# A change to a kernel

A Trainium2 kernel in Tile for eight cores. Each change is traced through the code before it is run; then its result is given, and at the end why.

## The inputs

From the reference program:

~~~python
D_MODEL = 1024
BATCH = 1
SEQ = 512
DEPTH = 1
PLE_DIM = 256
MOBA_HEADS = 8
MOBA_HEAD_DIM = D_MODEL // 16
MOBA_WIDTH = MOBA_HEADS * MOBA_HEAD_DIM
MOBA_BLOCK = 256
MOBA_TOPK = 3
MOBA_Q_CHUNK = 64
RET_HEADS = 4
RET_HEAD_DIM = D_MODEL // 8
RET_WIDTH = RET_HEADS * RET_HEAD_DIM
RET_CHUNK = 256
MIX_WIDTH = MOBA_WIDTH + RET_WIDTH
IN_PROJ_WIDTH = 3 * MOBA_WIDTH + 4 * RET_WIDTH
SEQ_PAD_MULTIPLE = 256
D_FF = 2816
CONV_WIDTH = 3
RMS_EPS = 1e-6
GN_EPS = 1e-5
kernel_name = "hymba_moba_retnet_convffn_ple"
_drawn_inputs = setup_float32
def setup_float32(seed: int = 0) -> dict:
    key = jax.random.key(0)
    ks = jax.random.split(key, 17)
    f32 = jnp.float32
    def nrm(k, shape, scale):
        return jax.random.normal(k, shape, f32) * scale
    def gain(k, shape):
        return 1.0 + 0.02 * jax.random.normal(k, shape, f32)
    return {
        "x": nrm(ks[0], (BATCH, SEQ, D_MODEL), 1.0),
        "p": nrm(ks[1], (DEPTH, BATCH, SEQ, PLE_DIM), 1.0),
        "attn_norm": gain(ks[2], (DEPTH, D_MODEL)),
        "w_in": nrm(ks[3], (DEPTH, D_MODEL, IN_PROJ_WIDTH), D_MODEL ** -0.5),
        "ret_norm": gain(ks[4], (DEPTH, RET_WIDTH)),
        "w_out": nrm(ks[5], (DEPTH, MIX_WIDTH, D_MODEL), MIX_WIDTH ** -0.5),
        "ffn_norm": gain(ks[6], (DEPTH, D_MODEL)),
        "w_up": nrm(ks[7], (DEPTH, D_MODEL, D_FF), D_MODEL ** -0.5),
        "w_gate": nrm(ks[8], (DEPTH, D_MODEL, D_FF), D_MODEL ** -0.5),
        "conv_w": nrm(ks[9], (DEPTH, CONV_WIDTH, D_FF), CONV_WIDTH ** -0.5),
        "conv_b": nrm(ks[10], (DEPTH, D_FF), 0.01),
        "w_down": nrm(ks[11], (DEPTH, D_FF, D_MODEL), D_FF ** -0.5),
        "ple_norm": gain(ks[12], (DEPTH, D_MODEL)),
        "w_ple": nrm(ks[13], (DEPTH, PLE_DIM, D_MODEL), PLE_DIM ** -0.5),
        "w_ple_gate": nrm(ks[14], (DEPTH, D_MODEL, D_MODEL), D_MODEL ** -0.5),
        "final_norm": gain(ks[15], (D_MODEL,)),
    }
def setup_float32(seed=0):
    import zlib
    import numpy as np
    out = dict(_drawn_inputs(seed))
    spreads = {}
    factors = {'attn_norm': 3.098,
     'ret_norm': 7.192,
     'ffn_norm': 10.718,
     'conv_b': 31.787,
     'ple_norm': 200.0,
     'final_norm': 23.374,
     'p': 6.569,
     'w_ple': 6.536,
     'w_ple_gate': 8.0}
    for name, (base, spread) in spreads.items():
        noise = np.random.default_rng([zlib.crc32(name.encode()), seed]).standard_normal(out[name].shape)
        drawn = base * np.exp(spread * noise) if base else spread * noise
        out[name] = __import__('jax').numpy.asarray(drawn.astype(out[name].dtype))
    for name, factor in factors.items():
        out[name] = (out[name] * factor).astype(out[name].dtype)
    return out
def setup_inputs():
    return {k: jnp.asarray(v).astype(jnp.bfloat16) for k, v in setup_float32(0).items()}
~~~

## The kernel

This version passes the check below.

~~~python
import math
import numpy as np
from concourse import mybir, bass
ALL = ("core_a", "core_b", "hbm")
F32, F16, BF = mybir.dt.float32, mybir.dt.float16, mybir.dt.bfloat16
I32 = mybir.dt.int32
ACT = mybir.ActivationFunctionType
ALU = mybir.AluOpType
AX = mybir.AxisListType
ENG = mybir.EngineType
S, D, NC = 512, 1024, 8
NH = 2
T = S // NH
RC = T // NC
NR = NH * RC
FF = 2816 // NC
MT = ((0, 128), (128, 128), (256, 96))
GROUP = [list(range(8))]
def input_shard_spec():
    return {
        "w_out": (None, None, ALL),
        "w_up": (None, None, ALL),
        "w_gate": (None, None, ALL),
        "w_down": (None, ALL, None),
        "conv_w": (None, None, ALL),
        "conv_b": (None, ALL),
    }
def kernel(tc, ins, outs):
    nc = tc.nc
    V, A, G, PE, SP = nc.vector, nc.scalar, nc.gpsimd, nc.tensor, nc.sync
    out = outs[0]
    x = ins["x"][0]
    w_in = ins["w_in"][0]
    head = np.zeros((8, 128, 2), np.float32)
    for c in range(8):
        head[c, :, 0] = 2.0 ** -(c + 1)
        head[c, :, 1] = math.log1p(-(2.0 ** (-5 - c // 2)))
    head_d = nc.inline_tensor(head, name="head_consts")
    stack = []
    def enter(cm):
        stack.append(cm)
        return cm.__enter__()
    sb = enter(tc.tile_pool(name="sb", bufs=1))
    wk = enter(tc.tile_pool(name="wk", bufs=2))
    pq = enter(tc.tile_pool(name="pq", bufs=8, space=bass.MemoryType.PSUM))
    def psum(shape, dt=F32):
        return pq.tile(shape, dt, name="p")
    pid = SP.partition_id()
    enter(tc.manual_schedule(engines={ENG.PE, ENG.Activation, ENG.DVE, ENG.SP}))
    xx2 = [sb.tile([128, 2, D], BF, name=f"x{i}", tag=f"big{i}") for i in range(2)]
    xt = [xx2[i // 2][:, i % 2, :] for i in range(4)]
    A.preload_act_table_set("natural_log_exp_and_others")
    va = sb.tile([8, 128], BF, name="va")
    A.dma_start(out=va[:], in_=ins["attn_norm"][0].rearrange("(k p) -> k p", p=128))
    for i in range(4):
        (SP, A)[i // 2].dma_start(out=xt[i], in_=x[128 * i:128 * i + 128, :])
    vec = sb.tile([16, 128], BF, name="vec")
    for j, src in enumerate((ins["ple_norm"][0], ins["final_norm"])):
        A.dma_start(out=vec[8 * j:8 * j + 8, :], in_=src.rearrange("(k p) -> k p", p=128))
    headc = sb.tile([128, 2], F32, name="headc")
    SP.dma_start(out=headc[:], in_=head_d[bass.ds(pid, 1), :, :].rearrange("a p c -> (a p) c"))
    def wcols(dst, off, n):
        return SP.dma_start(out=dst, in_=w_in[:, bass.ds(off, n)].rearrange("(k p) c -> p k c", p=128))
    pair = (pid // 2) * 128
    own = pid * 64
    oth = (pid // 2) * 256 + 64 - pid * 64
    wmqk = sb.tile([128, 8, 128], BF, name="wmqk")
    wrqk = sb.tile([128, 8, 256], BF, name="wrqk")
    wv = sb.tile([128, 8, 256], BF, name="wv")
    wcols(wmqk[:, :, 0:64], own, 64)
    wcols(wmqk[:, :, 64:128], own + 512, 64)
    wcols(wrqk[:, :, 0:128], pair + 1536, 128)
    wcols(wrqk[:, :, 128:256], pair + 2048, 128)
    wcols(wv[:, :, 0:64], own + 1024, 64)
    wcols(wv[:, :, 64:128], own + 2560, 64)
    wcols(wv[:, :, 128:192], oth + 2560, 64)
    wcols(wv[:, :, 192:256], own + 3072, 64)
    gret = sb.tile([128, 1], BF, name="gret")
    SP.dma_start(out=gret[64:128, :], in_=ins["ret_norm"][0, bass.ds(own, 64)].rearrange("(p o) -> p o", o=1))
    fno = sb.tile([128, 1], BF, name="fno")
    SP.dma_start(out=fno[:], in_=ins["ffn_norm"][0, bass.ds(pid * 128, 128)].rearrange("(p o) -> p o", o=1))
    wo = sb.tile([128, 8, 128], BF, name="wo")
    for p0 in (0, 64):
        SP.dma_start(out=wo[p0:p0 + 64], in_=ins["w_out"][0, 8 * p0:8 * p0 + 512, :].rearrange("(r p) n -> p r n", p=64))
    xr = sb.tile([128, 4, 128], BF, name="xr")
    SP.dma_start(out=xr[:], in_=x[:, bass.ds(pid * 128, 128)].rearrange("(i p) c -> p i c", p=128))
    cvr = sb.tile([4, FF], BF, name="cvr")
    SP.dma_start(out=cvr[0:3, :], in_=ins["conv_w"][0])
    SP.dma_start(out=cvr[3:4, :], in_=ins["conv_b"][:, :])
    wu = sb.tile([128, 8, FF], BF, name="wu")
    wg = sb.tile([128, 8, FF], BF, name="wg")
    for q in range(2):
        SP.dma_start(out=wu[:, 4 * q:4 * q + 4, :],
                     in_=ins["w_up"][0, 512 * q:512 * q + 512, :].rearrange("(k p) c -> p k c", p=128))
    def sp_after(anchor, **kw):
        d = SP.dma_start(**kw)
        tc.add_manual_dep(d.ins, anchor.ins.name,
                          mybir.DependencyInfo(mybir.DependencyClass.Sync, mybir.DependencyReason.DATA),
                          reason="load order")
    def load_wg(anchor):
        for q in range(2):
            sp_after(anchor, out=wg[:, 4 * q:4 * q + 4, :],
                     in_=ins["w_gate"][0, 512 * q:512 * q + 512, :].rearrange("(k p) c -> p k c", p=128))
    wd = sb.tile([128, 3, D], BF, name="wd")
    po = sb.tile([NR, 256], BF, name="po")
    wp = sb.tile([128, 2, D], BF, name="wp")
    wpg = sb.tile([128, 8, D], BF, name="wpg")
    def load_rest(anchor):
        sp_after(anchor, out=wd[:, 0:2, :], in_=ins["w_down"][0, 0:256, :].rearrange("(k p) n -> p k n", p=128))
        sp_after(anchor, out=wd[0:96, 2, :], in_=ins["w_down"][0, 256:352, :])
        for h in range(NH):
            sp_after(anchor, out=po[RC * h:RC * h + RC, :], in_=ins["p"][0, 0, bass.ds(pid * RC + T * h, RC), :])
        sp_after(anchor, out=wp[:], in_=ins["w_ple"][0].rearrange("(k p) n -> p k n", p=128))
        for q in range(4):
            sp_after(anchor, out=wpg[:, 2 * q:2 * q + 2, :],
                     in_=ins["w_ple_gate"][0, 256 * q:256 * q + 256, :].rearrange("(k p) n -> p k n", p=128))
    wrm = sb.tile([128, 512], BF, name="wrm")
    V.memset(wrm[:], 0.0)
    ones16 = sb.tile([128, 128], F16, name="ones16")
    V.memset(ones16[:], 1.0)
    id16 = sb.tile([128, 128], F16, name="id16")
    G.affine_select(id16[:], ones16[:], [[-1, 128]], ALU.is_equal, 0.0, base=0, channel_multiplier=1)
    idb = sb.tile([128, 128], BF, name="idb")
    V.tensor_copy(idb[:], id16[:])
    onesb = sb.tile([128, 128], BF, name="onesb")
    V.memset(onesb[:], 1.0)
    cst = sb.tile([128, 5], F32, name="cst")
    V.memset(cst[:, 0:1], 1e-6)
    V.memset(cst[:, 1:2], 1e-5)
    V.memset(cst[:, 2:3], -0.5 * math.log(128.0))
    V.memset(cst[:, 3:5], -0.5)
    eps6, eps5, lns = cst[:, 0:1], cst[:, 1:2], cst[:, 2:3]
    diff = sb.tile([128, 512], F32, name="diff", tag="big2")
    G.iota(diff[:], [[1, 512]], base=0, channel_multiplier=-1, allow_small_or_imprecise_dtypes=True)
    ones32 = sb.tile([128, 128], F32, name="ones32")
    V.memset(ones32[:], 1.0)
    id32 = sb.tile([128, 128], F32, name="id32")
    V.tensor_copy(id32[:], id16[:])
    def warm(n, cols=512):
        ps = psum([128, 512])
        for _ in range(n):
            PE.matmul(ps[:, 0:cols], wrm[:, 0:128], wrm[:, 0:cols], start=True, stop=True)
    gT = sb.tile([128, 32], F32, name="gT")
    def load_gains():
        gps = psum([128, 8], BF)
        PE.transpose(gps[:], va[:], idb[0:8, 0:8])
        V.tensor_copy(gT[:, 0:8], gps[:])
    def load_gains2():
        gps = psum([128, 16], BF)
        PE.transpose(gps[:], vec[:], idb[0:16, 0:16])
        V.tensor_copy(gT[:, 16:32], gps[:])
    def gbc(j, n=RC):
        return gT[:, 8 * j:8 * j + 8].unsqueeze(2).to_broadcast([128, 8, n])
    decay = sb.tile([128, 512], F32, name="decay")
    alibi = sb.tile([128, 512], F16, name="alibi")
    def tables_act():
        dect = sb.tile([128, 512], F32, name="dect", tag="big3")
        A.activation(dect[:], diff[:], ACT.Exp, scale=headc[:, 1:2], bias=lns)
        G.affine_select(decay[:], dect[:], [[1, 512]], ALU.is_ge, 0.0, base=0, channel_multiplier=-1)
    def tables_dve():
        alt = sb.tile([128, 512], F16, name="alt")
        V.tensor_scalar(alt[:], diff[:], -384.0, headc[:, 0:1], ALU.add, ALU.mult)
        G.affine_select(alibi[:], alt[:], [[-1, 512]], ALU.is_ge, -60000.0, base=384, channel_multiplier=1)
    cw = sb.tile([128, 3, 4], F32, name="cw")
    def conv_consts():
        cps = psum([128, 3, 4], BF)
        for m, (c0, cn) in enumerate(MT):
            PE.transpose(cps[0:cn, m, :], cvr[:, c0:c0 + cn], idb[0:4, 0:4])
        V.tensor_copy(cw[:, 0:2, :], cps[:, 0:2, :])
        V.tensor_copy(cw[0:96, 2, :], cps[0:96, 2, :])
    hT = sb.tile([128, 8, S], F16, name="hT")
    rs1 = sb.tile([128, 4], F32, name="rs1")
    ss1 = sb.tile([128, 4], F32, name="ss1")
    def norm_sq(i, eng):
        junk = wk.tile([128, D], BF, name="junk")
        if eng is A:
            A.activation(junk[:], xt[i], ACT.Square, scale=1.0 / 32, accum_out=ss1[:, i:i + 1])
        else:
            V.scalar_tensor_tensor(junk[:], xt[i], 1.0 / D, xt[i], ALU.mult, ALU.mult,
                                   accum_out=ss1[:, i:i + 1])
    def norm_rs(i):
        A.activation(rs1[:, i:i + 1], ss1[:, i:i + 1], ACT.Ln, bias=eps6)
        A.activation(rs1[:, i:i + 1], rs1[:, i:i + 1], ACT.Exp, scale=-0.5)
    nps = {}
    ndg = {}
    def norm_dg(i):
        dg = sb.tile([128, 128], F16, name=f"dg{i}")
        A.activation(dg[:], id16[:], ACT.Copy, scale=rs1[:, i:i + 1])
        ndg[i] = dg
    def norm_mm(i):
        dg = ndg[i]
        for kk in range(2):
            ps = psum([128, 4, 128])
            for k in range(4):
                kc = 4 * kk + k
                PE.matmul(ps[:, k, :], xt[i][:, 128 * kc:128 * kc + 128], dg[:], start=True, stop=True)
            nps[i, kk] = ps
    def norm_ev(i, kk, eng):
        ps = nps[i, kk]
        if eng is V:
            V.tensor_tensor(hT[:, 4 * kk:4 * kk + 4, 128 * i:128 * i + 128], ps[:],
                            gT[:, 4 * kk:4 * kk + 4].unsqueeze(2).to_broadcast([128, 4, 128]), ALU.mult)
        else:
            for k in range(4 * kk, 4 * kk + 4):
                A.activation(hT[:, k, 128 * i:128 * i + 128], ps[:, k - 4 * kk, :], ACT.Copy, scale=gT[:, k:k + 1])
    xrT = sb.tile([128, S], F32, name="xrT")
    peT = sb.tile([128, 8, NR], F32, name="peT")
    fnf = sb.tile([128, 1], F32, name="fnf")
    def own_cols():
        ps = psum([128, 4, 128], BF)
        for i in range(4):
            PE.transpose(ps[:, i, :], xr[:, i, :], idb[:])
        A.activation(xrT[:], ps[:].rearrange("p i c -> p (i c)"), ACT.Copy)
        V.tensor_copy(fnf[:], fno[:])
    def ple_part():
        ps = psum([128, 2, NR], BF)
        for k in range(2):
            PE.transpose(ps[:, k, :], po[:, 128 * k:128 * k + 128], idb[0:NR, 0:NR])
        pT = sb.tile([128, 2, NR], BF, name="pT")
        V.tensor_copy(pT[:], ps[:])
        ps2 = psum([128, 8, NR])
        for m in range(8):
            for k in range(2):
                PE.matmul(ps2[:, m, :], wp[:, k, 128 * m:128 * m + 128], pT[:, k, :], start=(k == 0), stop=(k == 1))
        A.activation(peT[:], ps2[:], ACT.Copy, scale=0.5)
    qT = sb.tile([64, S], F16, name="qT")
    kT = sb.tile([64, S], F16, name="kT")
    rqT = sb.tile([128, S], F16, name="rqT")
    rkT = sb.tile([128, S], F16, name="rkT")
    vvh = [sb.tile([128, 2, 192], F16, name=f"vv{h}") for h in range(NH)]
    vv = [vvh[i // 2][:, i % 2, :] for i in range(4)]
    def hs(h):
        return slice(T * h, T * h + T)
    pqk, pr_, = {}, {}
    def qk_mm(h):
        ps = psum([128, T])
        for k in range(8):
            PE.matmul(ps[:], wmqk[:, k, :], hT[:, k, hs(h)], start=(k == 0), stop=(k == 7))
        pqk[h] = ps
    def qk_ev(h):
        A.activation(qT[:, hs(h)], pqk[h][0:64, :], ACT.Copy, scale=0.125)
        V.tensor_copy(kT[:, hs(h)], pqk[h][64:128, :])
    def r_mm(h, j):
        ps = psum([128, T])
        for k in range(8):
            PE.matmul(ps[:], wrqk[:, k, 128 * j:128 * j + 128], hT[:, k, hs(h)], start=(k == 0), stop=(k == 7))
        pr_[h, j] = ps
    def r_ev(h, j, eng):
        dst = (rqT, rkT)[j]
        if eng is A:
            A.activation(dst[:, hs(h)], pr_[h, j][:], ACT.Copy)
        else:
            V.tensor_copy(dst[:, hs(h)], pr_[h, j][:])
    pvs, sgs = {}, {}
    def v_mm(h):
        ps = psum([128, 2, 256])
        for ii in range(2):
            i = 2 * h + ii
            for k in range(8):
                PE.matmul(ps[:, ii, :], hT[:, k, 128 * i:128 * i + 128], wv[:, k, :], start=(k == 0), stop=(k == 7))
        pvs[h] = ps
    def v_ev(h):
        A.activation(vvh[h][:], pvs[h][:, :, 0:192], ACT.Copy)
    def g_act(h):
        e = sb.tile([128, 2, 64], F32, name=f"sge{h}")
        sgs[h] = e
        A.activation(e[:], pvs[h][:, :, 192:256], ACT.Exp, scale=-1.0)
        A.activation(e[:], e[:], ACT.Ln, bias=1.0)
        A.activation(e[:], e[:], ACT.Exp, scale=-1.0)
    def g_ev(h):
        V.tensor_tensor(sgs[h][:], sgs[h][:], pvs[h][:, :, 192:256], ALU.mult)
    mixT = [sb.tile([128, 8, RC], F16, name=f"mixT{h}") for h in range(NH)]
    def mixcols(h, p0, ii, n=128):
        return mixT[h][p0:p0 + 64].rearrange("p s r -> p (s r)")[:, 128 * ii:128 * ii + n]
    prs, dgl, ptp = {}, {}, {}
    scs, lls = {}, {}
    def sc_mm(i):
        n = 128 * (i + 1)
        sc = psum([128, 512])
        PE.matmul(sc[:, 0:n], id16[:], alibi[:, 384 - 128 * i:512], start=True, stop=False)
        PE.matmul(sc[:, 0:n], qT[:, 128 * i:128 * i + 128], kT[:, 0:n], start=False, stop=True)
        scs[i] = sc
    def sc_exp(i):
        n = 128 * (i + 1)
        sc = scs[i]
        nm = sb.tile([128, 1], F32, name=f"nm{i}")
        V.tensor_reduce(nm[:], sc[:, 0:n], AX.X, ALU.max, negate=True)
        pr = sb.tile([128, n], F16, name=f"pr{i}")
        l = sb.tile([128, 1], F32, name=f"l{i}")
        A.activation(pr[:], sc[:, 0:n], ACT.Exp, bias=nm[:], accum_out=l[:])
        prs[i], lls[i] = pr, l
    def sc_dg(i):
        rl = sb.tile([128, 1], F32, name=f"rl{i}")
        V.reciprocal(rl[:], lls[i][:])
        dg = sb.tile([128, 128], F16, name=f"dgl{i}")
        A.activation(dg[:], id16[:], ACT.Copy, scale=rl[:])
        dgl[i] = dg
    def moba_t(i, eng):
        n = 128 * (i + 1)
        pt = psum([128, 512])
        for j in range(i + 1):
            PE.matmul(pt[:, 128 * j:128 * j + 128], prs[i][:, 128 * j:128 * j + 128], dgl[i][:], start=True, stop=True)
        pts = sb.tile([128, n], F16, name=f"pts{i}")
        if eng is A:
            A.activation(pts[:], pt[:, 0:n], ACT.Copy)
        else:
            V.tensor_copy(pts[:], pt[:, 0:n])
        ptp[i] = pts
    mos = {}
    def mo_mm(h):
        o = psum([64, T])
        for ii in range(2):
            i = 2 * h + ii
            for j in range(i + 1):
                PE.matmul(o[:, 128 * ii:128 * ii + 128], vv[j][:, 0:64], ptp[i][:, 128 * j:128 * j + 128],
                          start=(j == 0), stop=(j == i))
        mos[h] = o
    def mo_ev(h):
        A.activation(mixcols(h, 0, 0, T), mos[h][:], ACT.Copy)
    stt = {}
    def ret_s(h):
        for j in range(2 * (h + 1)):
            q0 = max(T * h, 128 * j)
            w = T * h + T - q0
            ps = psum([128, T])
            PE.matmul(ps[:, 0:w], rkT[:, 128 * j:128 * j + 128], rqT[:, q0:q0 + w], start=True, stop=True)
            st = sb.tile([128, w], F16, name=f"st{h}{j}")
            stt[h, j] = (st, q0)
            V.tensor_tensor(st[:], ps[:, 0:w], decay[:, q0 - 128 * j:q0 - 128 * j + w], ALU.mult)
    ons = {}
    ops = {}
    def ret_o(h):
        o = psum([128, 2, 128])
        for ii in range(2):
            i = 2 * h + ii
            for j in range(i + 1):
                st, q0 = stt[h, j]
                c = 128 * i - q0
                PE.matmul(o[:, ii, :], st[:, c:c + 128], vv[j][:, 64:192], start=(j == 0), stop=(j == i))
        ops[h] = o
    def ret_gn(h):
        o = ops[h]
        ba = wk.tile([128, 2, 2], F32, name="ba")
        bs = wk.tile([128, 2, 6], F32, name="bs")
        for ii in range(2):
            V.bn_stats(bs[:, ii, :], o[:, ii, :])
        for ii in range(2):
            V.bn_aggr(ba[:, ii, :], bs[:, ii, :])
        rs = wk.tile([128, 2], F32, name="grs")
        A.activation(rs[:], ba[:, :, 1], ACT.Ln, bias=eps5)
        A.activation(rs[:], rs[:], ACT.Exp, scale=-0.5)
        on = sb.tile([128, 2, 64], F32, name=f"on{h}")
        for ii in range(2):
            V.tensor_scalar(on[:, ii, :], o[:, ii, 0:64], ba[:, ii, 0:1], rs[:, ii:ii + 1], ALU.subtract, ALU.mult)
        og = sb.tile([128, 2, 64], F16, name=f"og{h}")
        V.tensor_tensor(og[:], on[:], sgs[h][:], ALU.mult)
        ons[h] = og
    def ret_t(h):
        tp = psum([128, T], F16)
        for ii in range(2):
            PE.transpose(tp[64:128, 128 * ii:128 * ii + 128], ons[h][:, ii, :], id16[:])
        return V.tensor_scalar(mixcols(h, 64, 0, T), tp[64:128, :], gretf[64:128, :], None, ALU.mult)
    def rsqrt_dve(ps, eps, mul=1.0):
        xx = wk.tile([128, RC], F32, name="nx")
        V.tensor_scalar(xx[:], ps, 1.0 / D, eps, ALU.mult, ALU.add)
        sh = wk.tile([128, RC], I32, name="nsh")
        V.tensor_scalar(sh[:], xx[:].bitcast(I32), 1, None, ALU.logical_shift_right)
        y = wk.tile([128, RC], F32, name="ny")
        V.tensor_scalar(y[:].bitcast(I32), sh[:], -1.0, float(0x5F3759DF), ALU.mult, ALU.add)
        a = wk.tile([128, RC], F32, name="na")
        for _ in range(2):
            V.tensor_tensor(a[:], y[:], y[:], ALU.mult)
            V.scalar_tensor_tensor(a[:], a[:], -0.5, xx[:], ALU.mult, ALU.mult)
            V.scalar_tensor_tensor(y[:], a[:], 1.5, y[:], ALU.add, ALU.mult)
        return y
    def bc(t):
        return t[:].unsqueeze(1).to_broadcast([128, 8, RC])
    def sumsq(src):
        sq = wk.tile([128, 8, RC], BF, name="sq")
        A.activation(sq[:], src, ACT.Square)
        ps = psum([128, RC])
        for m in range(8):
            PE.matmul(ps[:], onesb[:], sq[:, m, :], start=(m == 0), stop=(m == 7))
        return ps
    def gather(dst, src, stream, **kw):
        with tc.collective(replica_groups=GROUP, shared_outs=[dst], sems=1, stream=stream) as cc:
            inc = cc.remote_dma_broadcast_einops(dst, src, remote_sem=cc.sems[0], **kw)
            cc.wait_inc(cc.sems[0], inc, acquire=[dst])
    hA, mixR = {}, {}
    x2o, rdg, part, rsb = {}, {}, {}, {}
    ssA = {}
    def attn_send(h):
        mixR[h] = sb.tile([128, 8, T], F16, name=f"mixR{h}")
        gather(mixR[h][:], mixT[h][:].rearrange("p s r -> p (s r)"), f"m{h}", repeat="R P F -> S P R F")
    pao, sqs = {}, {}
    def ao_mm(h):
        ps = psum([128, T])
        for r in range(8):
            PE.matmul(ps[:], wo[:, r, :], mixR[h][:, r, :], start=(r == 0), stop=(r == 7))
        pao[h] = ps
    def attn_out(h):
        x2 = sb.tile([128, T], F32, name=f"x2o{h}")
        x2o[h] = x2
        V.tensor_tensor(x2[:], pao[h][:], xrT[:, hs(h)], ALU.add)
        sq = wk.tile([128, T], BF, name="sqo")
        A.activation(sq[:], x2[:], ACT.Square)
        h2 = sb.tile([128, T], F16, name=f"h2{h}")
        V.tensor_scalar(h2[:], x2[:], fnf[:], None, ALU.mult)
        hA[h] = sb.tile([128, 8, T], F16, name=f"hA{h}")
        gather(hA[h][:], h2[:], f"g{h}", repeat="R P F -> S P R F")
        sqs[h] = sq
    def ao_ss(h):
        sq, x2 = sqs[h], x2o[h]
        ss = psum([128, 2])
        for t in range(2):
            PE.matmul(ss[:, t:t + 1], sq[:, 128 * t:128 * t + 128], onesb[:, 0:1], start=True, stop=True)
        so = sb.tile([128, 2], F32, name=f"so{h}")
        V.tensor_copy(so[:], ss[:])
        ssA[h] = sb.tile([128, 8, 2], F32, name=f"ssA{h}")
        gather(ssA[h][:], so[:], f"s{h}", repeat="R P F -> S P R F")
        part[h] = sb.tile([128, 8, 9, RC], BF, name=f"part{h}", tag=f"big{h}")
        A.activation(part[h][:, :, 8, :].bitcast(F16), x2[:].rearrange("p (s r) -> p s r", s=8), ACT.Copy)
    def rows_dg(h):
        s2 = sb.tile([128, 2], F32, name=f"s2{h}")
        V.tensor_reduce(s2[:], ssA[h][:].rearrange("p r t -> p t r"), AX.X, ALU.add)
        G.tensor_scalar(s2[:], s2[:], 1.0 / D, 1e-6, ALU.mult, ALU.add)
        r2 = sb.tile([128, 2], F32, name=f"r2{h}")
        G.tensor_tensor(r2[:], s2[:], cst[:, 3:5], ALU.pow)
        dg = sb.tile([128, 2, 128], F32, name=f"dgr{h}")
        for t in range(2):
            V.tensor_scalar(dg[:, t, :], id32[:], r2[:, t:t + 1], None, ALU.mult)
        rdg[h] = dg
    def rows_bc(h):
        ps = psum([128, T])
        PE.matmul(ps[:], ones32[:], rdg[h][:].rearrange("p t c -> p (t c)"), start=True, stop=True)
        rsb[h] = sb.tile([128, T], F32, name=f"rsb{h}")
        A.activation(rsb[h][:], ps[:], ACT.Copy)
    act, fps = {}, {}
    up = [sb.tile([128, S + 2], F32, name=f"u{m}") for m in range(3)]
    for m in range(3):
        G.memset(up[m][:, 0:2], 0.0)
    def ffn_mm(h, m):
        c0, cn = MT[m]
        ps = psum([128, 2, T])
        fps[h, m] = ps
        for j, w in enumerate((wu, wg)):
            for k in range(8):
                mm = PE.matmul(ps[0:cn, j, :], w[:, k, c0:c0 + cn], hA[h][:, k, :], start=(k == 0), stop=(k == 7))
        return mm
    fg, fc = {}, {}
    def act_a(h, m):
        c0, cn = MT[m]
        ps, u, t = fps[h, m], up[m], T * h
        V.tensor_tensor(u[0:cn, t + 2:t + T + 2], ps[0:cn, 0, :], rsb[h][0:cn], ALU.mult)
        c = wk.tile([128, T], F32, name="cv")
        A.activation(c[0:cn], u[0:cn, t + 2:t + T + 2], ACT.Identity, scale=cw[0:cn, m, 2:3], bias=cw[0:cn, m, 3:4])
        gs = wk.tile([128, T], F16, name="gs")
        V.tensor_tensor(gs[0:cn], ps[0:cn, 1, :], rsb[h][0:cn], ALU.mult)
        fg[h, m], fc[h, m] = gs, c
    def act_b(h, m):
        c0, cn = MT[m]
        c, u, t = fc[h, m], up[m], T * h
        V.scalar_tensor_tensor(c[0:cn], u[0:cn, t + 1:t + T + 1], cw[0:cn, m, 1:2], c[0:cn], ALU.mult, ALU.add)
        V.scalar_tensor_tensor(c[0:cn], u[0:cn, t:t + T], cw[0:cn, m, 0:1], c[0:cn], ALU.mult, ALU.add)
        ge = wk.tile([128, T], F16, name="ge")
        A.activation(ge[0:cn], c[0:cn], ACT.Gelu_apprx_tanh)
        fc[h, m] = ge
    def act_c(h, m):
        c0, cn = MT[m]
        a = sb.tile([128, T], BF, name=f"act{h}{m}")
        act[h, m] = a
        V.tensor_tensor(a[0:cn], fc[h, m][0:cn], fg[h, m][0:cn], ALU.mult)
    def down(h, mp):
        ps = psum([128, 2, T])
        for j in range(2):
            m = 2 * mp + j
            for k, (c0, cn) in enumerate(MT):
                PE.matmul(ps[:, j, :], wd[0:cn, k, 128 * m:128 * m + 128], act[h, k][0:cn], start=(k == 0), stop=(k == 2))
        for j in range(2):
            m = 2 * mp + j
            dst = part[h][:, :, m, :]
            src = ps[:, j, :].rearrange("p (s r) -> p s r", s=8)
            if m % 8 in (1, 3, 5, 7):
                V.tensor_copy(dst, src)
            else:
                A.activation(dst, src, ACT.Copy)
    ts = {}
    def tail_send(h):
        rcv = sb.tile([128, 8, 9 * RC], BF, name=f"rcv{h}")
        ts["rcv", h] = rcv
        gather(rcv[:], part[h][:].rearrange("p s m r -> p s (m r)"), f"r{h}", rearrange="R P S F -> S P R F")
    def tail_acc(h):
        rcv = ts["rcv", h]
        ps = psum([128, 8 * RC])
        for r in range(8):
            PE.matmul(ps[:], idb[:], rcv[:, r, 0:8 * RC], start=(r == 0), stop=(r == 7))
        x3 = sb.tile([128, 8, RC], F32, name=f"x3{h}")
        V.tensor_tensor(x3[:], ps[:].rearrange("p (m r) -> p m r", m=8),
                        rcv[:, :, 8 * RC:].bitcast(F16), ALU.add)
        x3h = sb.tile([128, 8, RC], F16, name=f"x3h{h}")
        V.scalar_tensor_tensor(x3h[:], x3[:], 1.0 / 16, gbc(2), ALU.mult, ALU.mult)
        ts["x3", h], ts["x3h", h] = x3, x3h
    def tail_z(h):
        x3, x3h = ts["x3", h], ts["x3h", h]
        ss = sumsq(x3[:])
        z = [psum([128, 4, RC]) for _ in range(2)]
        for m in range(8):
            for k in range(8):
                PE.matmul(z[m // 4][:, m % 4, :], wpg[:, k, 128 * m:128 * m + 128], x3h[:, k, :],
                          start=(k == 0), stop=(k == 7))
        rs = rsqrt_dve(ss[:], 1e-6)
        x4 = sb.tile([128, 8, RC], F32, name=f"x4{h}")
        rb = rs[:].unsqueeze(1).to_broadcast([128, 4, RC])
        for a in range(2):
            v = x4[:, 4 * a:4 * a + 4, :]
            V.tensor_tensor(v, z[a][:], rb, ALU.mult)
            A.activation(v, v, ACT.Tanh, scale=8.0)
        for a in range(2):
            v = x4[:, 4 * a:4 * a + 4, :]
            V.scalar_tensor_tensor(v, v, 1.0, peT[:, 4 * a:4 * a + 4, RC * h:RC * h + RC], ALU.add, ALU.mult)
        sq = sb.tile([128, 8, RC], BF, name=f"sqy{h}")
        for a in range(2):
            v = x4[:, 4 * a:4 * a + 4, :]
            V.tensor_tensor(v, v, x3[:, 4 * a:4 * a + 4, :], ALU.add)
            A.activation(sq[:, 4 * a:4 * a + 4, :], v, ACT.Square)
        ts["x4", h], ts["sq", h] = x4, sq
    def tail_y(h):
        x4 = ts["x4", h]
        sq = ts["sq", h]
        ss = psum([RC, 1])
        for m in range(8):
            PE.matmul(ss[:], sq[:, m, :], onesb[:, 0:1], start=(m == 0), stop=(m == 7))
        xg = wk.tile([128, 8, RC], BF, name="xgy")
        V.tensor_tensor(xg[:], x4[:], gbc(3), ALU.mult)
        tp = psum([RC, 8, 128], BF)
        for m in range(8):
            PE.transpose(tp[:, m, :], xg[:, m, :], idb[:])
        rs = rsqrt_rows(ss[:], h)
        y = sb.tile([RC, D], BF, name=f"y{h}", tag=f"big{2 + h}")
        V.tensor_scalar(y[:, 0:512], tp[:, 0:4, :].rearrange("p m c -> p (m c)"), rs[:], None, ALU.mult)
        A.activation(y[:, 512:1024], tp[:, 4:8, :].rearrange("p m c -> p (m c)"), ACT.Copy, scale=rs[:])
        yall = sb.tile([RC, 8, D], BF, name=f"yall{h}")
        gather(yall[:], y[:], f"y{h}", repeat="R P F -> S P R F")
        SP.dma_start(out=out[0, T * h:T * h + T, :].rearrange("(s r) n -> r s n", s=8), in_=yall[:])
    def rsqrt_rows(ps, h):
        t = wk.tile([RC, 4], F32, name="nr")
        if h == 1:
            V.tensor_scalar(t[:, 0:1], ps, 1.0 / D, 1e-6, ALU.mult, ALU.add)
            r = wk.tile([RC, 1], F32, name="nrr")
            G.tensor_tensor(r[:], t[:, 0:1], cst[0:RC, 3:4], ALU.pow)
            return r
        xx, y, a = t[:, 0:1], t[:, 1:2], t[:, 2:3]
        sh = wk.tile([RC, 1], I32, name="nrs")
        V.tensor_scalar(xx, ps, 1.0 / D, 1e-6, ALU.mult, ALU.add)
        V.tensor_scalar(sh[:], xx.bitcast(I32), 1, None, ALU.logical_shift_right)
        V.tensor_scalar(y.bitcast(I32), sh[:], -1.0, float(0x5F3759DF), ALU.mult, ALU.add)
        for _ in range(2):
            V.tensor_tensor(a, y, y, ALU.mult)
            V.scalar_tensor_tensor(a, a, -0.5, xx, ALU.mult, ALU.mult)
            V.scalar_tensor_tensor(y, a, 1.5, y, ALU.add, ALU.mult)
        r = wk.tile([RC, 1], F32, name="nrr")
        V.tensor_copy(r[:], y)
        return r
    warm(10)
    norm_sq(0, A)
    norm_sq(1, V)
    norm_rs(0)
    norm_dg(0)
    load_gains()
    norm_rs(1)
    norm_dg(1)
    norm_mm(0)
    warm(1)
    norm_ev(0, 0, V)
    norm_ev(0, 1, V)
    norm_sq(2, A)
    norm_sq(3, V)
    norm_rs(2)
    norm_dg(2)
    norm_mm(1)
    warm(3)
    norm_rs(3)
    norm_dg(3)
    norm_ev(1, 0, V)
    norm_ev(1, 1, V)
    norm_mm(2)
    tables_dve()
    qk_mm(0)
    norm_ev(2, 0, V)
    norm_ev(2, 1, A)
    qk_ev(0)
    norm_mm(3)
    sc_mm(0)
    sc_mm(1)
    norm_ev(3, 0, V)
    norm_ev(3, 1, A)
    qk_mm(1)
    sc_exp(0)
    sc_exp(1)
    qk_ev(1)
    tables_act()
    r_mm(0, 0)
    r_mm(0, 1)
    sc_mm(2)
    sc_mm(3)
    sc_dg(0)
    sc_dg(1)
    r_ev(0, 0, A)
    r_ev(0, 1, V)
    sc_exp(2)
    sc_exp(3)
    ret_s(0)
    moba_t(0, V)
    moba_t(1, V)
    v_mm(0)
    gretf = sb.tile([128, 1], F32, name="gretf")
    V.tensor_copy(gretf[64:128, :], gret[64:128, :])
    v_ev(0)
    g_act(0)
    g_ev(0)
    ret_o(0)
    mo_mm(0)
    r_mm(1, 0)
    r_mm(1, 1)
    ret_gn(0)
    mo_ev(0)
    mixed = ret_t(0)
    attn_send(0)
    load_wg(mixed)
    sc_dg(2)
    sc_dg(3)
    r_ev(1, 0, A)
    r_ev(1, 1, V)
    own_cols()
    v_mm(1)
    ret_s(1)
    moba_t(2, A)
    moba_t(3, A)
    ao_mm(0)
    v_ev(1)
    attn_out(0)
    g_act(1)
    ret_o(1)
    mo_mm(1)
    conv_consts()
    load_gains2()
    g_ev(1)
    ao_ss(0)
    ret_gn(1)
    mo_ev(1)
    warm(3)
    ret_t(1)
    attn_send(1)
    warm(3)
    rows_dg(0)
    ffn_mm(0, 0)
    rows_bc(0)
    ao_mm(1)
    attn_out(1)
    A.preload_act_table_set("gelu_apprx_tanh_and_others")
    ffn_mm(0, 1)
    act_a(0, 0)
    act_b(0, 0)
    ao_ss(1)
    ffn_mm(0, 2)
    act_a(0, 1)
    act_c(0, 0)
    act_b(0, 1)
    rows_dg(1)
    load_rest(ffn_mm(1, 0))
    rows_bc(1)
    act_a(0, 2)
    act_c(0, 1)
    act_b(0, 2)
    ffn_mm(1, 1)
    act_a(1, 0)
    act_c(0, 2)
    act_b(1, 0)
    down(0, 0)
    down(0, 1)
    down(0, 2)
    act_a(1, 1)
    act_c(1, 0)
    down(0, 3)
    tail_send(0)
    ffn_mm(1, 2)
    act_b(1, 1)
    act_a(1, 2)
    act_c(1, 1)
    act_b(1, 2)
    ple_part()
    act_c(1, 2)
    tail_acc(0)
    for mp in range(4):
        down(1, mp)
    tail_send(1)
    tail_z(0)
    tail_y(0)
    warm(3)
    tail_acc(1)
    tail_z(1)
    tail_y(1)
    for cm in reversed(stack):
        cm.__exit__(None, None, None)
~~~

## The check

Each version is built for the chip and then run in the instruction-level simulator with its race detector on. The run must end, and the outputs must be finite and agree with the reference within bounds. A version can fail by a data race, a semaphore race, a deadlock, NaN or inf, wrong values, a read of memory that it has not written, or a refusal by the build. The simulator fills memory that was never written with NaN and refuses most reads of bytes that still belong to an earlier tile. Tile gives a tile its slot at its first write; tiles of one tag take their slots in the order in which the code first writes them, while other ready work may be reordered; a deadlock over slots is found when the kernel is built. The race detector takes semaphore waits and drains, with what follows from them, as order. Queue order serves between TensorE's matmuls and transposes, except in the row-tile case below; on another engine it does not order a compute instruction's write after an earlier compute instruction's read, whatever the distance. It also counts as data races, when nothing orders them, two engines on one PSUM bank and 32-partition quadrant, reads included; two matmuls from different row tiles of one tiling mode into one bank and quadrant; and two Pool instructions in which different Q7 cores both read or both write the same 16 partitions, the cores being counted from each operand's start partition. A wait on an engine's compute instruction covers its earlier compute instructions. Most reads of SBUF or PSUM bytes last written under another tensor's name are refused, padding included.

## Change 1, to the kernel above

~~~diff
--- before.py
+++ after.py
@@ -97,17 +97,17 @@
         tc.add_manual_dep(d.ins, anchor.ins.name,
                           mybir.DependencyInfo(mybir.DependencyClass.Sync, mybir.DependencyReason.DATA),
                           reason="load order")
-    def load_wg(anchor):
-        for q in range(2):
-            sp_after(anchor, out=wg[:, 4 * q:4 * q + 4, :],
+    for q in range(2):
+        SP.dma_start(out=wg[:, 4 * q:4 * q + 4, :],
                      in_=ins["w_gate"][0, 512 * q:512 * q + 512, :].rearrange("(k p) c -> p k c", p=128))
     wd = sb.tile([128, 3, D], BF, name="wd")
     po = sb.tile([NR, 256], BF, name="po")
     wp = sb.tile([128, 2, D], BF, name="wp")
     wpg = sb.tile([128, 8, D], BF, name="wpg")
-    def load_rest(anchor):
+    def load_wd(anchor):
         sp_after(anchor, out=wd[:, 0:2, :], in_=ins["w_down"][0, 0:256, :].rearrange("(k p) n -> p k n", p=128))
         sp_after(anchor, out=wd[0:96, 2, :], in_=ins["w_down"][0, 256:352, :])
+    def load_rest(anchor):
         for h in range(NH):
             sp_after(anchor, out=po[RC * h:RC * h + RC, :], in_=ins["p"][0, 0, bass.ds(pid * RC + T * h, RC), :])
         sp_after(anchor, out=wp[:], in_=ins["w_ple"][0].rearrange("(k p) n -> p k n", p=128))
@@ -422,10 +422,14 @@
         A.activation(part[h][:, :, 8, :].bitcast(F16), x2[:].rearrange("p (s r) -> p s r", s=8), ACT.Copy)
     def rows_dg(h):
         s2 = sb.tile([128, 2], F32, name=f"s2{h}")
+        rdg["s2", h] = s2
         V.tensor_reduce(s2[:], ssA[h][:].rearrange("p r t -> p t r"), AX.X, ALU.add)
         G.tensor_scalar(s2[:], s2[:], 1.0 / D, 1e-6, ALU.mult, ALU.add)
         r2 = sb.tile([128, 2], F32, name=f"r2{h}")
         G.tensor_tensor(r2[:], s2[:], cst[:, 3:5], ALU.pow)
+        rdg["r2", h] = r2
+    def rows_dg2(h):
+        r2 = rdg["r2", h]
         dg = sb.tile([128, 2, 128], F32, name=f"dgr{h}")
         for t in range(2):
             V.tensor_scalar(dg[:, t, :], id32[:], r2[:, t:t + 1], None, ALU.mult)
@@ -480,7 +484,7 @@
             m = 2 * mp + j
             dst = part[h][:, :, m, :]
             src = ps[:, j, :].rearrange("p (s r) -> p s r", s=8)
-            if m % 8 in (1, 3, 5, 7):
+            if m in (1, 4, 7):
                 V.tensor_copy(dst, src)
             else:
                 A.activation(dst, src, ACT.Copy)
@@ -494,21 +498,27 @@
         ps = psum([128, 8 * RC])
         for r in range(8):
             PE.matmul(ps[:], idb[:], rcv[:, r, 0:8 * RC], start=(r == 0), stop=(r == 7))
+        ts["acc", h] = ps
+    def tail_x3(h):
+        rcv = ts["rcv", h]
         x3 = sb.tile([128, 8, RC], F32, name=f"x3{h}")
-        V.tensor_tensor(x3[:], ps[:].rearrange("p (m r) -> p m r", m=8),
+        V.tensor_tensor(x3[:], ts["acc", h][:].rearrange("p (m r) -> p m r", m=8),
                         rcv[:, :, 8 * RC:].bitcast(F16), ALU.add)
         x3h = sb.tile([128, 8, RC], F16, name=f"x3h{h}")
         V.scalar_tensor_tensor(x3h[:], x3[:], 1.0 / 16, gbc(2), ALU.mult, ALU.mult)
         ts["x3", h], ts["x3h", h] = x3, x3h
-    def tail_z(h):
+    def tail_zmm(h):
         x3, x3h = ts["x3", h], ts["x3h", h]
-        ss = sumsq(x3[:])
+        ts["ssz", h] = sumsq(x3[:])
         z = [psum([128, 4, RC]) for _ in range(2)]
         for m in range(8):
             for k in range(8):
                 PE.matmul(z[m // 4][:, m % 4, :], wpg[:, k, 128 * m:128 * m + 128], x3h[:, k, :],
                           start=(k == 0), stop=(k == 7))
-        rs = rsqrt_dve(ss[:], 1e-6)
+        ts["z", h] = z
+    def tail_z(h):
+        x3, z = ts["x3", h], ts["z", h]
+        rs = rsqrt_dve(ts["ssz", h][:], 1e-6)
         x4 = sb.tile([128, 8, RC], F32, name=f"x4{h}")
         rb = rs[:].unsqueeze(1).to_broadcast([128, 4, RC])
         for a in range(2):
@@ -574,123 +584,126 @@
     norm_ev(0, 0, V)
     norm_ev(0, 1, V)
     norm_sq(2, A)
-    norm_sq(3, V)
     norm_rs(2)
     norm_dg(2)
     norm_mm(1)
-    warm(3)
+    warm(2)
+    norm_ev(1, 0, V)
+    norm_ev(1, 1, V)
+    norm_sq(3, A)
+    tables_dve()
+    qk_mm(0)
+    qk_ev(0)
     norm_rs(3)
     norm_dg(3)
-    norm_ev(1, 0, V)
-    norm_ev(1, 1, V)
     norm_mm(2)
-    tables_dve()
-    qk_mm(0)
-    norm_ev(2, 0, V)
-    norm_ev(2, 1, A)
-    qk_ev(0)
-    norm_mm(3)
     sc_mm(0)
     sc_mm(1)
-    norm_ev(3, 0, V)
-    norm_ev(3, 1, A)
-    qk_mm(1)
+    norm_ev(2, 0, V)
     sc_exp(0)
     sc_exp(1)
-    qk_ev(1)
     tables_act()
     r_mm(0, 0)
     r_mm(0, 1)
-    sc_mm(2)
-    sc_mm(3)
     sc_dg(0)
     sc_dg(1)
+    norm_ev(2, 1, V)
     r_ev(0, 0, A)
     r_ev(0, 1, V)
-    sc_exp(2)
-    sc_exp(3)
+    norm_mm(3)
+    moba_t(0, V)
     ret_s(0)
-    moba_t(0, V)
     moba_t(1, V)
     v_mm(0)
+    norm_ev(3, 0, V)
+    norm_ev(3, 1, A)
     gretf = sb.tile([128, 1], F32, name="gretf")
     V.tensor_copy(gretf[64:128, :], gret[64:128, :])
     v_ev(0)
     g_act(0)
-    g_ev(0)
     ret_o(0)
     mo_mm(0)
-    r_mm(1, 0)
-    r_mm(1, 1)
+    qk_mm(1)
+    g_ev(0)
     ret_gn(0)
     mo_ev(0)
     mixed = ret_t(0)
     attn_send(0)
-    load_wg(mixed)
+    load_wd(mixed)
+    qk_ev(1)
+    r_mm(1, 0)
+    sc_mm(2)
+    sc_mm(3)
+    sc_exp(2)
+    sc_exp(3)
+    r_mm(1, 1)
+    r_ev(1, 0, A)
+    r_ev(1, 1, V)
     sc_dg(2)
     sc_dg(3)
-    r_ev(1, 0, A)
-    r_ev(1, 1, V)
     own_cols()
     v_mm(1)
     ret_s(1)
-    moba_t(2, A)
-    moba_t(3, A)
     ao_mm(0)
     v_ev(1)
     attn_out(0)
+    ao_ss(0)
+    moba_t(2, A)
+    moba_t(3, A)
     g_act(1)
     ret_o(1)
     mo_mm(1)
     conv_consts()
     load_gains2()
     g_ev(1)
-    ao_ss(0)
     ret_gn(1)
     mo_ev(1)
-    warm(3)
+    rows_dg(0)
+    warm(4)
     ret_t(1)
     attn_send(1)
-    warm(3)
-    rows_dg(0)
+    rows_dg2(0)
     ffn_mm(0, 0)
     rows_bc(0)
+    ffn_mm(0, 1)
+    act_a(0, 0)
+    act_a(0, 1)
+    act_b(0, 0)
     ao_mm(1)
     attn_out(1)
     A.preload_act_table_set("gelu_apprx_tanh_and_others")
-    ffn_mm(0, 1)
-    act_a(0, 0)
-    act_b(0, 0)
+    ffn_mm(0, 2)
     ao_ss(1)
-    ffn_mm(0, 2)
-    act_a(0, 1)
+    act_a(0, 2)
+    act_b(0, 1)
     act_c(0, 0)
-    act_b(0, 1)
+    act_b(0, 2)
+    act_c(0, 1)
     rows_dg(1)
+    act_c(0, 2)
+    rows_dg2(1)
     load_rest(ffn_mm(1, 0))
     rows_bc(1)
-    act_a(0, 2)
-    act_c(0, 1)
-    act_b(0, 2)
-    ffn_mm(1, 1)
     act_a(1, 0)
-    act_c(0, 2)
-    act_b(1, 0)
     down(0, 0)
     down(0, 1)
     down(0, 2)
-    act_a(1, 1)
-    act_c(1, 0)
     down(0, 3)
     tail_send(0)
+    ffn_mm(1, 1)
+    act_a(1, 1)
+    act_b(1, 0)
     ffn_mm(1, 2)
+    ple_part()
+    act_a(1, 2)
     act_b(1, 1)
-    act_a(1, 2)
+    act_c(1, 0)
     act_c(1, 1)
+    tail_acc(0)
     act_b(1, 2)
-    ple_part()
+    tail_x3(0)
+    tail_zmm(0)
     act_c(1, 2)
-    tail_acc(0)
     for mp in range(4):
         down(1, mp)
     tail_send(1)
@@ -698,6 +711,8 @@
     tail_y(0)
     warm(3)
     tail_acc(1)
+    tail_x3(1)
+    tail_zmm(1)
     tail_z(1)
     tail_y(1)
     for cm in reversed(stack):
~~~

### Trace

1. The hunks, in order.
 - `wg` loads: now plain `SP.dma_start`, no anchor. Same tile, same slices.
 - `load_wd(anchor)`: split out of `load_rest`; writes `wd`.
 - `rows_dg` split into `rows_dg` (`s2`, `r2`) and `rows_dg2` (`dgr`); keys `("s2",h)`, `("r2",h)` put in `rdg`.
 - `down`: DVE evacuates m in (1,4,7), ACT the other five.
 - `tail_acc` split into `tail_acc` and `tail_x3`; `tail_z` split into `tail_zmm` and `tail_z`.
 - Call order: norm, qk, scores, retention, FFN and tail calls moved. Tags affected include `p` (8 PSUM slots), and in `wk` (2 slots each) `junk`, `cv`, `gs`, `ge`, `sq`.

2. `wg` loads. Does anything read `wg` early, or did the anchor protect a tile? `wg` is its own tile in `sb`, `bufs=1`, with no shared tag, so nothing older occupies its bytes. The reader is `ffn_mm`, and Tile derives the wait from the DMA write. The two loads write columns 0-3 and 4-7 of dim 1; all eight k are covered. Closed: only the load order changes.

3. `wd` loads. `load_wd(mixed)` is called after `mixed = ret_t(0)`, and `ret_t` returns the DVE `tensor_scalar`. Rows 0-127 of k=0,1 and rows 0-95 of k=2 are written; `down` reads `wd[0:cn, k, ...]` with cn=96 for k=2. Both loads precede `down(0, 0)` in the code. `load_rest(ffn_mm(1, 0))` still issues `po`, `wp`, `wpg` before `ple_part()` and `tail_zmm(0)`. Closed.

4. `rows_dg2`. It reads `r2 = rdg["r2", h]`, written on Pool in `rows_dg(h)`, and ends with the unchanged `rdg[h] = dg`. Calls: `rows_dg(0)`, `rows_dg2(0)`, `rows_bc(0)`; `rows_dg(1)`, `rows_dg2(1)`, `rows_bc(1)`. The string-first tuple keys do not clash with the integer keys. `ao_ss(0)`, which fills `ssA[0]`, comes before `rows_dg(0)`. Closed.

5. `down` evacuation. For mp=0, m=0 goes to ACT and m=1 to DVE; for mp=2, m=4 to DVE and m=5 to ACT. One PSUM tile then has two reading engines, as it had before for every mp. The PSUM page says two engines on one bank and quadrant collide, and Tile serializes accesses to one tile's bank. For mp=1 both m=2 and m=3 are on ACT. Closed.

6. Norm and score order. `norm_sq(3, A)` writes `ss1[:,3]` before `norm_rs(3)`. `qk_mm(0)` reads columns 0-255 of `hT`, filled by `norm_ev(0,*)` and `norm_ev(1,*)`, both earlier. `qk_mm(1)` and `v_mm(1)` read columns 256-511, filled by `norm_ev(2,*)` and `norm_ev(3,*)`, both earlier. `sc_mm(2)` and `sc_mm(3)` follow `qk_ev(1)`. `ret_o(0)` follows `ret_s(0)` and `v_ev(0)`; `ret_gn(0)` follows `g_ev(0)`. `mo_mm(1)` follows `moba_t(2, A)`, `moba_t(3, A)` and `v_ev(1)`. Closed.

7. PSUM slots in the early part. At `r_mm(0, 1)` the tiles not yet released by earlier code are at most the two of `norm_mm(2)`, two scores and two `r_mm`: six. `norm_mm(3)` comes after `norm_ev(2, 1, V)`. In the tail, `tail_zmm(0)` holds `ssz` and two `z` until `tail_z(0)`; `down(1, mp)` in between takes one at a time. At most eight are needed. Closed.

8. `wk` slots in the FFN, h=0. The order is `act_a(0,0)`, `act_a(0,1)`, `act_b(0,0)`, then `act_a(0,2)`, `act_b(0,1)`, `act_c(0,0)`, `act_b(0,2)`, `act_c(0,1)`.
 - `cv`: the third first write, ACT in `act_a(0,2)`, needs `cv(0,0)` released. Its last reader is the Gelu in `act_b(0,0)`, which is earlier. Fits.
 - `ge`: the third is in `act_b(0,2)`; the first is released by `act_c(0,0)`, earlier. Fits.
 - `gs`: `gs = wk.tile([128, T], F16, name="gs")`. Slot 1 goes to (0,0), slot 2 to (0,1). The third first write is `V.tensor_tensor(gs[0:cn], ps[0:cn, 1, :], ...)` in `act_a(0,2)`. Who has read `gs(0,0)` by then? Only `V.tensor_tensor(a[0:cn], fc[h, m][0:cn], fg[h, m][0:cn], ALU.mult)` in `act_c(0,0)` reads it, and that stands after `act_a(0,2)`.

9. Can DVE run `act_c(0,0)` first? Both instructions are on `V`, and `enter(tc.manual_schedule(engines={ENG.PE, ENG.Activation, ENG.DVE, ENG.SP}))` names DVE, so its stream is taken in the code's order. The write of `gs(0,2)` waits for the release of `gs(0,0)`, the release waits for `act_c(0,0)`, and `act_c(0,0)` stands behind that write on the same engine. That is a cycle.

10. Does another slot or tag break it? `wk` is still `bufs=2`. Explicit names set the sharing: in `sb` with `bufs=1` the live per-half tiles carry `f"..."` names, while `gs` carries a constant one, so all six `gs` share two slots. The old order was a(0,0), a(0,1), c(0,0), a(0,2): the third write came after the first release, two live at most. The new order has three live.

11. The same count for h=1: `act_a(1,0)`, `act_a(1,1)`, `act_a(1,2)`, then `act_c(1,0)`. When `act_a(1,0)` is reached `gs(0,1)` and `gs(0,2)` would be free, but `act_a(1,2)` again needs `gs(1,0)`, read only by the later `act_c(1,0)`. A second cycle of the same kind.

12. Remaining: `tail_x3` reads `ts["acc", h]`, written by `tail_acc`, and `rcv` from `tail_send`; `tail_zmm` reads `x3` and `x3h` after `tail_x3`, for both h. `sq` has two slots and two uses. Nothing adverse there.

13. Weighing: the only fault found is the `gs` slot cycle, which depends on no timing and is met when slots are assigned at the build. The one doubt is whether the manual order on DVE could be relaxed by the scheduler; the printed line names DVE, which speaks against it. The forecast is a deadlock over the `gs` slots, at `act_a(0, 2)`.

Verdict before the run: it deadlocks (chance of passing: 8 in 100).

### Result

The version deadlocked.

~~~text
concourse.bass_interp.DeadlockException: Deadlock detected!
Tile gs_751 (needed by I-752, InstTensorTensor from kernel.py::462) is waiting for a slot of tag 'gs' (without tag= or offset=, a tile's tag is its name) of pool 'wk' (bufs=2); all of that tag's slots are held by gs_685, gs_690.
If the tiles on a line above must be live at the same time, raise bufs= for their tag or give some of them another tag.
Core 0, ins I-753, InstTensorScalarPtr from kernel.py::467 deadlocked waiting for instruction I-752, InstTensorTensor from kernel.py::462 to start in instruction I-753
Core 0, ins I-754, InstTensorScalarPtr from kernel.py::468 deadlocked waiting for instruction I-753, InstTensorScalarPtr from kernel.py::467 to complete in instruction I-754
Core 0, ins I-756, InstActivation from kernel.py::470 deadlocked waiting for instruction I-754, InstTensorScalarPtr from kernel.py::468 to complete in instruction I-756
Core 0, ins I-758, InstTensorTensor from kernel.py::476 deadlocked waiting for instruction I-754, InstTensorScalarPtr from kernel.py::468 to start in instruction I-758
Core 0, ins I-759, InstTensorScalarPtr from kernel.py::467 deadlocked waiting for instruction I-758, InstTensorTensor from kernel.py::476 to start in instruction I-759
Core 0, ins I-760, InstTensorScalarPtr from kernel.py::468 deadlocked waiting for instruction I-759, InstTensorScalarPtr from kernel.py::467 to complete in instruction I-760
Core 0, ins I-762, InstActivation from kernel.py::470 deadlocked waiting for instruction I-760, InstTensorScalarPtr from kernel.py::468 to complete in instruction I-762
Core 0, ins I-762, InstActivation from kernel.py::470 deadlocked waiting for instruction I-756, InstActivation from kernel.py::470 to start in instruction I-762
Core 0, ins I-764, InstTensorTensor from kernel.py::476 deadlocked waiting for instruction I-756, InstActivation from kernel.py::470 to complete in instruction I-764
Core 0, ins I-764, InstTensorTensor from kernels/tile_ow
~~~

## Trying a fix

Steps 8 to 11 found this fault. `gs_751`, needed by I-752 (line 462), is `gs(0,2)`; `gs_685` and `gs_690` are `gs(0,0)` and `gs(0,1)`; I-758 (line 476) is `act_c(0,0)`. A tag per `m` keeps the new order and mends both halves.

~~~diff
--- before.py
+++ after.py
@@ -459,5 +459,5 @@
         c = wk.tile([128, T], F32, name="cv")
         A.activation(c[0:cn], u[0:cn, t + 2:t + T + 2], ACT.Identity, scale=cw[0:cn, m, 2:3], bias=cw[0:cn, m, 3:4])
-        gs = wk.tile([128, T], F16, name="gs")
+        gs = wk.tile([128, T], F16, name=f"gs{m}")
         V.tensor_tensor(gs[0:cn], ps[0:cn, 1, :], rsb[h][0:cn], ALU.mult)
         fg[h, m], fc[h, m] = gs, c
~~~

Each tag `gs0`, `gs1`, `gs2` then has two slots for exactly two tiles, one per half, so no write of `gs` waits for a slot. Six slots of 512 bytes replace two: 2 KiB more per partition, on a rough total near 199,000 of about 212,800 bytes. `cv`, `ge` and `p` never exceed their slots when counted in code order. What remains is a fault hidden by the deadlock, such as the Gelu of `act_b(0, 0)` now ahead of the table preload. Chance of passing: 88 in 100.

The patched version passed the check.

The run confirms that two slots per `gs{m}` tag suffice in the new order, for both halves; the patched version was not run on a chip. The patch cures the fault for the check and gives up 2 KiB per partition, no overlap and no line of the change. Calling `act_c(0, 0)` before `act_a(0, 2)` and `act_c(1, 0)` before `act_a(1, 2)` would also mend it, at the cost of part of the new order.

## Why change 1 failed

The deciding rule is that a tile without `tag=` or `offset=` takes its name as its tag, as the message says, and that a slot of a full tag is free only once its holder's last use, read or write, has finished. On an engine listed in `manual_schedule` that reader cannot pass a write that stands before it. Before the change, `act_c(h, 0)` stood ahead of `act_a(h, 2)` in each half, so at most two `gs` were live.

On a chip. The build stops while the instructions are being ordered, so no program exists and nothing reaches a chip.

The trace in hindsight. The forecast was right, by the real cause. Steps 8 and 9 decided it.

Step 13's doubt, whether the DVE order could be relaxed, is settled by I-758 waiting for I-754 to start.

The second cycle, step 11's `act_a(1, 2)` before `act_c(1, 0)`, never showed by itself, the first stopping the build. The patched version keeps that call order but has no such cycle, as each `m` has its own tag, with one slot for each half.

To carry over. When calls on manually ordered engines are moved, find for each shared tag the first writes that need a slot already held by an earlier tile. Such a write deadlocks if every tile that holds one of that tag's slots has a use, on whichever engine it runs, that stands behind the write in a fixed order or waits for something that does.
